# A change to a kernel

A Trainium2 kernel in Tile for eight cores. Each change is traced through the code before it is run; then its result is given, and at the end why.

## The inputs

From the reference program:

~~~python
D_MODEL = 2048
BATCH = 1
SEQ = 256
DEPTH = 1
N_META = 16
HEAD_DIM = 128
Q_BLOCK = 128
ROPE_THETA = 10000.0
EPS = 1e-6
NEG = -1e30
A_HEADS = 8
A_WIDTH = A_HEADS * HEAD_DIM
A_KV_RANK = 512
IDX_HEADS = 16
IDX_DIM = 64
TOPK_MAX = 256
B_HEADS = 8
B_WIDTH = B_HEADS * HEAD_DIM
N_GROUPS = 4
EXPERTS_PER_GROUP = 4
N_EXPERTS = N_GROUPS * EXPERTS_PER_GROUP
TOP_K_IN_GROUP = 2
D_FF_EXPERT = 512
IN_SPLITS = (A_WIDTH, A_KV_RANK, IDX_HEADS * IDX_DIM, IDX_DIM, IDX_HEADS,
             B_WIDTH, B_WIDTH, B_WIDTH, B_HEADS, D_MODEL, D_MODEL)
IN_WIDTH = (A_WIDTH + A_KV_RANK + IDX_HEADS * IDX_DIM + IDX_DIM + IDX_HEADS
            + 3 * B_WIDTH + B_HEADS + 2 * D_MODEL)
kernel_name = 'hybrid_dsa_fox_hier_moe'
_drawn_inputs = setup_float32
def setup_float32(seed: int = 0) -> dict:
    key = jax.random.key(0)
    ks = jax.random.split(key, 24)
    f32 = jnp.float32
    def nrm(k, shape, scale):
        return jax.random.normal(k, shape, f32) * scale
    def gain(k, shape):
        return 1.0 + 0.05 * jax.random.normal(k, shape, f32)
    return {
        'x': nrm(ks[0], (BATCH, SEQ, D_MODEL), 1.0),
        'meta_tokens': nrm(ks[1], (N_META, D_MODEL), 1.0),
        'g_mix': gain(ks[2], (DEPTH, D_MODEL)),
        'w_in': nrm(ks[3], (DEPTH, D_MODEL, IN_WIDTH), D_MODEL ** -0.5),
        'g_kv': gain(ks[4], (DEPTH, A_KV_RANK)),
        'w_kv_up': nrm(ks[5], (DEPTH, A_KV_RANK, 2 * A_WIDTH), A_KV_RANK ** -0.5),
        'g_idx_k': gain(ks[6], (DEPTH, IDX_DIM)),
        'b_f': 3.0 + nrm(ks[7], (DEPTH, B_HEADS), 0.5),
        'w_branch_a': nrm(ks[8], (DEPTH, A_WIDTH, D_MODEL), A_WIDTH ** -0.5),
        'w_branch_b': nrm(ks[9], (DEPTH, B_WIDTH, D_MODEL), B_WIDTH ** -0.5),
        'w_out': nrm(ks[10], (DEPTH, D_MODEL, D_MODEL), D_MODEL ** -0.5),
        'g_ffn': gain(ks[11], (DEPTH, D_MODEL)),
        'w_group': nrm(ks[12], (DEPTH, D_MODEL, N_GROUPS), D_MODEL ** -0.5),
        'b_group': nrm(ks[13], (DEPTH, N_GROUPS), 0.01),
        'w_expert': nrm(ks[14], (DEPTH, D_MODEL, N_EXPERTS), D_MODEL ** -0.5),
        'b_expert': nrm(ks[15], (DEPTH, N_EXPERTS), 0.01),
        'w_gate_e': nrm(ks[16], (DEPTH, N_EXPERTS, D_MODEL, D_FF_EXPERT), D_MODEL ** -0.5),
        'w_up_e': nrm(ks[17], (DEPTH, N_EXPERTS, D_MODEL, D_FF_EXPERT), D_MODEL ** -0.5),
        'w_down_e': nrm(ks[18], (DEPTH, N_EXPERTS, D_FF_EXPERT, D_MODEL), D_FF_EXPERT ** -0.5),
        'g_final': gain(ks[19], (D_MODEL,)),
    }
def setup_float32(seed=0):
    import zlib
    import numpy as np
    out = dict(_drawn_inputs(seed))
    spreads = {}
    factors = {'b_group': 3.516, 'b_expert': 17.9}
    for name, (base, spread) in spreads.items():
        noise = np.random.default_rng([zlib.crc32(name.encode()), seed]).standard_normal(out[name].shape)
        drawn = base * np.exp(spread * noise) if base else spread * noise
        out[name] = __import__('jax').numpy.asarray(drawn.astype(out[name].dtype))
    for name, factor in factors.items():
        out[name] = (out[name] * factor).astype(out[name].dtype)
    return out
def setup_inputs():
    return {k: jnp.asarray(v).astype(jnp.bfloat16) for k, v in setup_float32(0).items()}
~~~

## The kernel

This version passes the check below. Parts that the changes do not touch are left out, as marked.

~~~python
import numpy as np
import ml_dtypes
import concourse.bass as bass
from concourse import mybir
from concourse.kernels.custom_comms.operand import get_peer_info
from concourse.libnrt import PhysicalAddress
BF = mybir.dt.bfloat16
F32 = mybir.dt.float32
ALU = mybir.AluOpType
ACT = mybir.ActivationFunctionType
AX = mybir.AxisListType
GROUPS = [list(range(8))]
EPS = 1e-6
NEG = -1e30
SH = ("core_a", "core_b", "hbm")
T = 272
NB = 512
CAP = 64
def input_shard_spec():
    return {
        "b_f": (None, SH),
        "w_branch_a": (None, None, SH),
# ... lines 23 to 32 left out
def _positions():
    return np.concatenate([np.arange(16, 272), np.arange(16)])
def _rope(dim):
    half = dim // 2
    inv = 10000.0 ** (-np.arange(half, dtype=np.float64) / half)
    ang = inv[np.arange(128) % half][:, None] * _positions()[None, :]
    return np.cos(ang), np.sin(ang)
def _pack(packs):
    off, o = {}, 0
    for n, a in packs:
        off[n] = (o, a.shape[1])
        o += a.shape[1]
    return np.concatenate([a for _, a in packs], 1), off
def _tables():
# ... lines 47 to 52 left out
    cf, of = _pack([
        ("jm", jm), ("slot", np.where(p % 64 < CAP, p % 64 + 1.0, -1000.0)[:, None]),
        ("pidx", np.stack([p, p + 128.0], 1)),
    ])
# ... lines 57 to 59 left out
def kernel(tc, ins, outs):
    nc = tc.nc
    V, S, G, PE = nc.vector, nc.scalar, nc.gpsimd, nc.tensor
    out = outs[0]
    c1n, off1, c2n, off2, cfn, foff, qxn = _tables()
    c1_d, c2_d = nc.inline_tensor(c1n, name="c1"), nc.inline_tensor(c2n, name="c2")
    cf_d, qx_d = nc.inline_tensor(cfn, name="cf"), nc.inline_tensor(qxn, name="qx")
    TOK = [(128, 0), (128, 128), (16, 256)]
    from contextlib import ExitStack
    with ExitStack() as top:
        top.enter_context(tc.manual_schedule())
        main = top.enter_context(tc.sbuf_pool(name="main", bufs=1))
        psum = top.enter_context(tc.psum_pool(name="psum", bufs=8))
        def ps(shape, dt=F32):
            return psum.tile(shape, dt, name="ps", tag="ps")
        def sb(name, shape, dt=F32, **kw):
            return main.tile(shape, dt, name=name, **kw)
        ID = sb("ID", [128, 128], BF)
        C1 = sb("C1", [128, c1n.shape[1]], BF)
        C2 = sb("C2", [128, c2n.shape[1]], BF)
        CF = sb("CF", [128, cfn.shape[1]])
        UP = sb("UP", [128, 256], BF)
        IDF = sb("IDF", [128, 128])
        DUP = sb("DUP", [64, 128], BF)
        RDUP = sb("RDUP", [64, 128], BF)
        KIDX = sb("KIDX", [128, T], BF)
        IOTA = sb("IOTA", [128, 64])
        DIAG = sb("DIAG", [128, 128], BF)
# ... lines 88 to 90 left out
        def c(n, a=0, b=None):
            if n == "up":
                return UP[:, a:128 if b is None else b]
            if n in made:
                return made[n][:, :]
            t, offs = (C1, off1) if n in off1 else (C2, off2)
            o, w = offs[n]
            return t[:, o + a:o + (w if b is None else b)]
        def f(n):
            if n in made:
                return made[n][:, :]
            o, w = foff[n]
            return CF[:, o:o + w]
        EPSC = sb("EPSC", [128, 1])
        G.memset(EPSC[:], EPS)
        def rsqrt(dst, src, tmp, scale=1.0, bias=0.0):
            S.activation(tmp, src, ACT.Ln, scale=scale, bias=bias)
            S.activation(dst, tmp, ACT.Exp, scale=-0.5)
        WU0 = sb("WU0", [128, 16, NB], BF)
        XX = sb("XX", [128, 4096 + 16 * T], BF, tag="wu1")
        KV = sb("KV", [65, 2048 + 8 * 260 + 16 * T], BF, tag="wg1")
        WB = sb("WB", [128, 2, 8, 256], BF, tag="WB")
        WBA, WBB = WB[:, 0], WB[:, 1]
        WO = sb("WO", [128, 16, 256], BF)
        WR = sb("WR", [128, 2, 20], BF)
        WRf = sb("WRf", [128, 2, 20])
        XO = sb("XO", [128, 2, 256], BF)
        XOT = sb("XOT", [128, 2, 256], BF)
        ONE1 = sb("ONE1", [128, 1])
        V.memset(ONE1[:], 1.0)
        GFL = sb("GFL", [128, 512], BF)
        GF, GL = GFL[:, 0:256], GFL[:, 256:512]
        BB = sb("BB", [128, 23])
# ... lines 124 to 126 left out
        X = XX[:, 0:4096].rearrange("p (t d) -> p t d", t=2)
        xT = XX[:, 4096:].rearrange("p (k t) -> p k t", k=16)
        XM = sb("XM", [128, 2048], BF, tag="tybG")
        fb = sb("fb", [128, 2, 8], BF)
        fbG = sb("fbG", [128, 8, 2, 8], BF)
        KO = 2048 + 8 * 260
        wkvu = KV[0:64, 0:2048].rearrange("p (s c) -> p s c", s=8)
        wkvs = KV[:, 2048:KO].rearrange("p (s c) -> p s c", s=8)
        ckv_all = KV[:, KO:KO + 8 * T].rearrange("p (s c) -> p s c", s=8)
        mk = KV[0:32, KO + 8 * T:].rearrange("p (s c) -> p s c", s=8)
        E65 = sb("E65", [65, 128], BF)
        G16 = sb("G16", [25, 128], BF)
        gT = sb("gT", [128, 25])
        qx = sb("qx", [128, 1])
        win = ins["w_in"][0]
        DEPTH = 4
        SYNC = mybir.DependencyInfo(mybir.DependencyClass.Sync, mybir.DependencyReason.DATA)
        queue, hold = [], []
        def small(o, i):
            nc.sync.dma_start(out=o, in_=i)
        def ld(o, i, eng=None, throttle=True):
            d = (eng or nc.sync).dma_start(out=o, in_=i)
            if throttle and len(queue) >= DEPTH:
                tc.add_manual_dep(d.ins, queue[-DEPTH].ins.name, SYNC, reason="pace loads")
            if hold:
                tc.add_manual_dep(d.ins, hold.pop().ins.name, SYNC, reason="leave the queues to an exchange")
            queue.append(d)
        def wload(tile_ap, cols, step, *between):
            src = cols.rearrange("(k p) c -> p k c", p=128)
            n = src.shape[1]
            between = list(between)
            for k in range(0, n, step):
                ld(tile_ap[:, k:k + step, :], src[:, k:k + step, :])
                if between:
                    small(*between.pop(0))
        V.memset(G16[:], 0.0)
        V.memset(XM[:], 0.0)
        G.iota(DIAG[:], [[1, 128]], base=0, channel_multiplier=-1, allow_small_or_imprecise_dtypes=True)
        warm = sb("warm", [128, 512], BF, tag="nb")
        G.memset(warm[:], 0.0)
        V.tensor_scalar(ID[:], DIAG[:], 0.0, None, op0=ALU.is_equal)
        G.memset(UP[:, 128:256], 1.0)
        G.iota(KIDX[:], [[1, T]], base=0, channel_multiplier=0, allow_small_or_imprecise_dtypes=True)
        G.memset(KIDX[:, 256:272], -1.0)
        G.iota(IOTA[:], [[1, 64]], base=1, channel_multiplier=0, allow_small_or_imprecise_dtypes=True)
        if CAP < 64:
            G.memset(IOTA[:, CAP:64], -1000.0)
        G.memset(E65[:], 0.0)
        G.memset(E65[64:65, :], 1.0)
        G.memset(wkvs[64:65], 0.0)
        G.memset(wkvs[:, :, 256:260], 0.0)
        G.memset(wkvs[64:65, :, 256:257], 1.0)
        ld(G16[0:16, :], ins["g_mix"][0].rearrange("(k p) -> k p", p=128), nc.scalar, False)
        ld(G16[16:24, 0:64], ins["g_kv"][0].rearrange("(k p) -> k p", p=64), nc.scalar, False)
        ld(G16[24:25, 0:64], ins["g_idx_k"][:, :], nc.scalar, False)
        ld(XM[0:16, :], ins["meta_tokens"][:, :], nc.scalar, False)
        S.preload_act_table_set("natural_log_exp_and_others")
        for hf in range(2):
            cs = slice(hf * 1024, hf * 1024 + 1024)
            for t in range(2):
                ld(X[:, t, cs], ins["x"][0, t * 128:(t + 1) * 128, cs], None, False)
        wkw = sb("wkw", [128, 16, 80], BF, tag="wkw")
        wload(wkw[:], win[:, 2560:2640], 8)
        XMr = sb("XMr", [128, 256], BF, tag="t1", bufs=2)
        small(XMr[:], ins["meta_tokens"].rearrange("t (e c) -> (t e) c", e=8))
        pid = nc.sync.partition_id()
        wqi = sb("wqi", [128, 16, 128], BF, tag="wvf")
        WP = sb("WP", [128, 2, 16, 256], BF, tag="wd1")
        odd = pid % 2
        C1s, C2s = sb("C1s", [32, c1n.shape[1]], BF, tag="yR"), sb("C2s", [64, c2n.shape[1]], BF, tag="tybG")
        ROW = sb("ROW", [1, 536], BF, tag="nb")
        wckv = sb("wckv", [128, 16, 72], BF, tag="wckv")
        kvs = ins["w_kv_up"][0].rearrange("(s p) c -> p s c", p=64)
        wload(wqi[:], win[:, bass.ds(pid * 128 + 1536, 128)], 4, (C1s[:], c1_d[:, :]))
        wload(WP[:, 0], win[:, bass.ds(pid * 128 + odd * (4688 - 128), 256)], 4,
              (fb[:], win[bass.ds(pid * 256, 256), 5712:5720].rearrange("(k p) c -> p k c", p=128)), (CF[:], cf_d[:, :]),
              (qx[:], qx_d[bass.ds(pid, 1), :, :].rearrange("a p m -> p (a m)")))
        wload(wckv[:, :, 0:64], win[:, bass.ds(pid * 64 + 1024, 64)], 8, (C2s[:], c2_d[:, :]), (ROW[:, 532:533], ins["b_f"][0].partition_broadcast(1)))
        ld(wkvu[:, :, 0:128], kvs[:, :, bass.ds(pid * 128, 128)])
        ld(wkvu[:, :, 128:256], kvs[:, :, bass.ds(pid * 128 + 1024, 128)])
        wload(WP[:, 1], win[:, bass.ds(pid * 128 + (odd * (1024 - 128) + 2640), 256)], 4,
              (ROW[:, 0:256], ins["g_ffn"][0].partition_broadcast(1)), (ROW[:, 256:512], ins["g_final"][:].partition_broadcast(1)),
              (ROW[:, 512:516], ins["b_group"][0].partition_broadcast(1)), (ROW[:, 516:532], ins["b_expert"][0].partition_broadcast(1)))
        junk = sb("junk", [128, 2, 2048], BF, tag="wd0")
        ss, sq, ssm = sb("ss", [128, 3]), sb("sq", [128, 2, 3]), sb("ssm", [128, 1])
        V.memset(sq[:], 0.0)
        fl = sb("fl", [128, 3])
        V.memset(fl[:], 0.0)
        for i in range(8):
            p = ps([128, 512])
            PE.matmul(p[:], warm[:, 0:128], warm[:], start=True, stop=True)
        pidv = V.partition_id()
        pidg = G.partition_id()
        H = [slice(0, 1024), slice(1024, 2048)]
        def squares(eng, src, a, j):
            o = junk[0:src.shape[0], 0 if eng is S else 1, H[a]]
            if eng is S:
                S.activation(o, src, ACT.Square, accum_out=sq[0:src.shape[0], a, j:j + 1])
            else:
                V.scalar_tensor_tensor(o, src, 1.0, src, op0=ALU.mult, op1=ALU.mult, accum_out=sq[0:src.shape[0], a, j:j + 1])
        squares(S, X[:, 0, H[0]], 0, 0)
        V.tensor_scalar(UP[:, 0:128], DIAG[:], 0.0, None, op0=ALU.is_ge)
        for R, w in ((R64, 32), (R128, 64)):
            to, fr = [r[:].rearrange("p (b h w) -> p b h w", h=2, w=w) for r in (R, ID)]
            V.tensor_scalar(to[:, :, 0], fr[:, :, 1], -1.0, None, op0=ALU.mult)
            V.tensor_copy(to[:, :, 1], fr[:, :, 0])
        V.tensor_reduce(S32[:], ID[:].rearrange("p (a m) -> p m a", a=4), axis=AX.X, op=ALU.add)
        V.tensor_copy(SEL32[:].rearrange("p (a m) -> p a m", a=4), S32[:].unsqueeze(1).to_broadcast([128, 4, 32]))
        V.tensor_copy(IDF[:], ID[:])
        SEL16 = sb("SEL16", [128, 16])
        V.tensor_reduce(SEL16[:], ID[:].rearrange("p (t e) -> p t e", e=8), axis=AX.X, op=ALU.add)
        G.tensor_copy(XO[:, 0, :], X[:, 0, bass.ds(pidg * 256, 256)])
        G.tensor_copy(XO[:, 1, :], X[:, 1, bass.ds(pidg * 256, 256)])
        p = ps([128, 25], BF)
        PE.transpose(p[:], G16[:], ID[0:25, 0:25])
        V.tensor_copy(gT[:], p[:])
        G.tensor_copy(DUP[:].rearrange("p (a m) -> p a m", a=2), ID[0:64, 0:64].unsqueeze(1).to_broadcast([64, 2, 64]))
        G.tensor_copy(RDUP[:].rearrange("p (a m) -> p a m", a=2), c("r64")[0:64, 0:64].unsqueeze(1).to_broadcast([64, 2, 64]))
        for k in range(16):
            t = ps([128, T], BF)
            for i in range(2):
                PE.transpose(t[:, i * 128:(i + 1) * 128], X[:, i, k * 128:(k + 1) * 128], ID[:])
            PE.matmul(t[:, 256:272], XM[:, k * 128:(k + 1) * 128], ID[:, 0:16], is_transpose=True)
            if k % 2 == 0:
                V.tensor_scalar(xT[:, k, :], t[:], gT[:, k:k + 1], None, op0=ALU.mult)
            else:
                S.activation(xT[:, k, :], t[:], ACT.Copy, scale=gT[:, k:k + 1])
        squares(V, X[:, 1, H[0]], 0, 1)
        squares(S, X[:, 0, H[1]], 1, 0)
        squares(V, X[:, 1, H[1]], 1, 1)
        V.scalar_tensor_tensor(junk[:, 1, 0:256], XMr[:], 1.0, XMr[:], op0=ALU.mult, op1=ALU.mult, accum_out=ssm[:])
        V.tensor_tensor(ss[:], sq[:, 0, :], sq[:, 1, :], op=ALU.add)
        def project(w, n):
            p = ps([128, n])
            for k in range(16):
                PE.matmul(p[:], w[:, k, :], xT[:, k, 0:n], start=(k == 0), stop=(k == 15))
            return p
        def rope(dst, raw, rot, cos, sin, n, nm):
            p = ps([128, n])
            PE.matmul(p[:], rot, raw[:], start=True, stop=True)
            t1 = sb("t1" + nm, [128, n], BF, tag="t1", bufs=2)
            t2 = sb("t2" + nm, [128, n], BF, tag="t2", bufs=2)
            V.tensor_tensor(t1[:], raw[:], cos, op=ALU.mult)
            V.tensor_tensor(t2[:], p[:], sin, op=ALU.mult)
            V.tensor_tensor(dst[:], t1[:], t2[:], op=ALU.add)
        pk = ps([80, T])
        for k in range(16):
            PE.matmul(pk[:], wkw[:, k, :], xT[:, k, :], start=(k == 0), stop=(k == 15))
        ksq = sb("ksq", [64, T], BF)
        S.activation(ksq[:], pk[0:64, :], ACT.Square, scale=0.125)
        wiT = sb("wiT", [80, 256])
        S.activation(wiT[64:80, :], pk[64:80, 0:256], ACT.Copy)
        pq = ps([128, 256])
        def queries(ks):
            for k in ks:
                PE.matmul(pq[:], wqi[:, k, :], xT[:, k, 0:256], start=(k == 0), stop=(k == 15))
        queries(range(8))
        pr = [[ps([128, T])]]
        def pair(b, h, ks):
            for k in ks:
                PE.matmul(pr[b][h][:], WP[:, b, k, h * 128:(h + 1) * 128], xT[:, k, :], start=(k == 0), stop=(k == 15))
        def replicate(dst, sel, src):
            for a in range(2):
                pp = ps([128, T])
                PE.matmul(pp[:], sel, src[:, a * T:(a + 1) * T], start=True, stop=True)
                S.activation(dst[:, a * T:(a + 1) * T], pp[:], ACT.Copy)
        replicate(C1, SEL32[0:32, :], C1s)
        p = ps([128, T])
        for i, (n, o) in enumerate(TOK[0:2]):
            PE.matmul(p[:, o:o + n], ss[0:n, i:i + 1].to_broadcast([n, 128]), IDF[0:n, 0:n], start=True, stop=True)
        PE.matmul(p[:, 256:272], ssm[:].to_broadcast([128, 128]), SEL16[:], start=True, stop=True)
        p16 = ps([16, 1])
        PE.matmul(p16[:], SEL16[:], ssm[:], start=True, stop=True)
        pm = ps([64, T])
        PE.matmul(pm[:], c("one")[0:64, 0:64], ksq[:], start=True, stop=True)
        epsb = sb("epsb", [64, T])
        V.tensor_scalar(epsb[:], p[0:64, :], EPS / 2048, EPS * EPS, op0=ALU.mult, op1=ALU.add)
        krs = sb("krs", [64, T], tag="krs")
        V.tensor_tensor(krs[:], pm[:], epsb[:], op=ALU.add)
        V.tensor_copy(ss[0:16, 2:3], p16[:])
        rsqrt(krs[:], krs[:], krs[:])
        wio = sb("wio", [80, 4, 32])
        V.tensor_copy(wio[64:80], wiT[64:80, bass.ds(pidv * 32, 32)].unsqueeze(1).to_broadcast([16, 4, 32]))
        queries(range(8, 16))
        pw = ps([128, 16])
        PE.matmul(pw[:], wio[64:80].rearrange("p j q -> p (j q)"), IDF[64:80, 64:80], start=True, stop=True)
        own = sb("own", [128, 16])
        V.tensor_copy(own[:], pw[:])
        prod = sb("prod", [128, 2, 2, 4])
        wsel = sb("wsel", [128, 4])
        for gh in range(2):
            V.tensor_tensor(prod[:, gh], own[:].rearrange("p (gl j gh) -> p gh gl j", gl=2, j=4, gh=2)[:, gh],
                            f("jm").unsqueeze(1).to_broadcast([128, 2, 4]), op=ALU.mult)
        V.tensor_reduce(wsel[:], prod[:].rearrange("p a b j -> p (a b) j"), axis=AX.X, op=ALU.add)
        qi = sb("qi", [128, 256], BF)
        S.activation(qi[:], pq[:], ACT.Copy)
        pair(0, 0, range(4))
        kin = sb("kin", [64, T], BF)
        V.scalar_tensor_tensor(kin[:], pk[0:64, :], gT[0:64, 24:25], krs[:], op0=ALU.mult, op1=ALU.mult)
        q_send = sb("q_send", [128, 256], BF)
        rope(q_send, qi, c("r64"), c("ci", 0, 256), c("si", 0, 256), 256, "qi")
        p1, p2 = ps([128, T]), ps([128, T])
        PE.matmul(p1[:], DUP[:], kin[:], start=True, stop=True)
        PE.matmul(p2[:], RDUP[:], kin[:], start=True, stop=True)
        kc_i, ks_i, kiR = sb("kc_i", [128, T], BF), sb("ks_i", [128, T], BF), sb("kiR", [128, T], BF)
        V.tensor_tensor(kc_i[:], p1[:], c("ci"), op=ALU.mult)
        V.tensor_tensor(ks_i[:], p2[:], c("si"), op=ALU.mult)
        V.tensor_tensor(kiR[:], kc_i[:], ks_i[:], op=ALU.add)
        pair(0, 0, range(4, 16))
        msb = sb("msb", [128, T], tag="msb")
        rsb = sb("rsb", [128, T])
        rsqrt(rsb[:], p[:], msb[:], 1 / 2048, EPSC[:, 0:1])
        def compress():
            for k in range(16):
                PE.matmul(pck[:], wckv[:, k, :], xT[:, k, :], start=(k == 0), stop=(k == 15))
        cm = sb("cm", [128, 2, T], BF)
        q_all = sb("q_all", [128, 8, 32], BF)
        RZ = sb("RZ", [128, 2, 2, 2, T], BF, tag="tyaG")
        with tc.collective(replica_groups=GROUPS, shared_outs=[q_all[:], ckv_all, RZ[:, 1], fbG[:], mk], sems=6) as cc:
            i0 = cc.remote_dma_broadcast_einops(q_all[:], q_send[:].rearrange("p (s q) -> p s q", s=8), remote_sem=cc.sems[0],
                                                rearrange="R p S q -> S p R q")
            i2 = cc.remote_dma_broadcast_einops(fbG[:], fb[:], remote_sem=cc.sems[4], repeat="R p k h -> S p R k h")
            cc.wait_inc(cc.sems[4], i2, acquire=[fbG[:]])
            G.tensor_copy(wckv[:, :, 64:72], fbG[:].rearrange("p r k h -> p (r k) h"))
            for t in range(2):
                G.tensor_scalar(cm[:, t, :], c("kidx"), f("pidx")[:, t:t + 1], NEG, op0=ALU.is_gt, op1=ALU.mult)
            rs3 = sb("rs3", [128, 3])
            rsqrt(rs3[:], ss[:], rs3[:], 1 / 2048, EPSC[:, 0:1])
            fsel = sb("fsel", [72, 1])
            rsq = sb("rsq", [128, 2])
            mine = sb("mine", [128, T], BF)
            cc.wait_inc(cc.sems[0], i0, acquire=[q_all[:]])
            selw = sb("selw", [128, 4, 128], BF)
            for g in range(4):
                V.tensor_scalar(selw[:, g, :], c("sel"), wsel[:, g:g + 1], None, op0=ALU.mult)
            V.tensor_scalar(mine[:], c("kidx"), qx[:, 0:1], NEG, op0=ALU.is_gt, op1=ALU.mult)
            S.activation(RZ[:, 0, 0, 0, :], pr[0][0][:], ACT.Copy)
# ... lines 364 to 373 left out
            for g in range(4):
                r = sb("relu", [128, T], BF, bufs=4)
                if g % 2:
                    V.tensor_scalar(r[:], pg4[g][:], 0.0, None, op0=ALU.max)
# ... lines 378 to 384 left out
            score = sb("score", [128, T])
            V.tensor_tensor(score[:], p_s[:], mine[:], op=ALU.add)
            V.tensor_scalar(rsq[:], rs3[:, 0:2], 128 ** -0.5, None, op0=ALU.mult)
            V.tensor_copy(fsel[64:72], IDF[64:72, bass.ds(pidv + 64, 1)])
# ... lines 389 to 392 left out
            def largest(i, cur):
                V.max(m8[:, i, :], cur[:])
                if i < 8:
                    V.match_replace(work[i % 2][:], m8[:, i, :], cur[:], -3e38)
                return work[i % 2]
# ... lines 398 to 402 left out
            S.activation(RZ[:, 0, 0, 1, :], pr[0][1][:], ACT.Copy)
            replicate(C2, DUP[:], C2s)
            pck = ps([72, T])
            compress()
# ... lines 407 to 429 left out
            pf_ = ps([128, 3])
            for i, (n, o) in enumerate(TOK):
                PE.matmul(pf_[0:n, i:i + 1], fT[64:72, o:o + n], fsel[64:72], start=True, stop=True)
            for i, (n, o) in enumerate(TOK):
                S.activation(fl[0:n, i:i + 1], pf_[0:n, i:i + 1], ACT.Identity, scale=rs3[0:n, i:i + 1], bias=bfcf[0:n])
            for i in range(4, 9):
# ... lines 436 to 478 left out
        va = sb("va", [128, 3, 128], BF)
        for i, (n, o) in enumerate(TOK):
            p = ps([128, 129])
            for r in range(8):
# ... lines 483 to 485 left out
        def ropes(dst, raw, w, nm):
            p = ps([128, w])
            PE.matmul(p[:], c("r128"), raw, start=True, stop=True)
            t1, t2 = sb("t1" + nm, [128, w], BF, tag="t1", bufs=2), sb("t2" + nm, [128, w], BF, tag="t2", bufs=2)
            V.tensor_tensor(t1[:], raw, c("ck", 0, w), op=ALU.mult)
            V.tensor_tensor(t2[:], p[:], c("sk", 0, w), op=ALU.mult)
            V.tensor_tensor(dst[:], t1[:], t2[:], op=ALU.add)
        V.tensor_tensor(ka[:], pka[:], crs[:], op=ALU.mult)
        ropes(kaR, ka[:], T, "ka")
        ropes(qaR, qa, 256, "qa")
        vb = sb("vb", [128, 3, 128], BF)
        pv = ps([128, 3, 128], BF)
        for i, (n, o) in enumerate(TOK):
            PE.transpose(pv[0:n, i, :], vT[:, o:o + n], ID[:])
        for i, (n, o) in enumerate(TOK):
            S.activation(vb[0:n, i, :], pv[0:n, i, :], ACT.Copy, scale=rs3[0:n, i:i + 1])
        S.preload_act_table_set("exp_and_others")
# ... lines 503 to 505 left out
        for o, w, terms in parts:
            terms = [(a, i, n, m) for i, n, m in terms for a in range(2)]
            for x, (a, i, n, m) in enumerate(terms):
                PE.matmul(pc[:, o:o + w], lh[0:n, a, i:i + 1].to_broadcast([n, 128]), c(m)[0:n, 0:w], start=(x == 0), stop=(x == len(terms) - 1))
        nb = sb("nb", [128, 2, T], tag="nb")
        for t in range(2):
            V.tensor_tensor(nb[:, t, :], cm[:, t, :], pc[:], op=ALU.subtract)
        GAB = sb("GAB", [128, 2, 16, 256], BF, tag="wd0")
        wload(GAB[:, 0], win[:, bass.ds(pid * 256 + 5720, 256)], 4)
        wload(GAB[:, 1], win[:, bass.ds(pid * 256 + 7768, 256)], 4)
        wload(WBA, ins["w_branch_a"][0], 4)
        small(WR[:, :, 0:4], ins["w_group"][0].rearrange("(k p) c -> p k c", p=128))
        wload(WBB, ins["w_branch_b"][0], 4)
        small(WR[:, :, 4:20], ins["w_expert"][0].rearrange("(k p) c -> p k c", p=128))
        wload(WO[:], ins["w_out"][0], 4)
        WG0 = sb("WG0", [128, 16, NB], BF, tag="wg0")
        wload(WG0[:], ins["w_gate_e"][0, 0], 2)
        wload(WU0[:], ins["w_up_e"][0, 0], 2)
        def gate_part(b, t, p, ks):
            for k in ks:
                PE.matmul(p[:], GAB[:, b, k, t * 128:(t + 1) * 128], xT[:, k, 0:256], start=(k == 0), stop=(k == 15))
            return b, t, p
        def gate(b, t):
            return gate_part(b, t, ps([128, 256]), range(16))
# ... lines 530 to 532 left out
        TILES = [[0, 2], [0, 1, 2]]
        sms, pes = {}, {}
        def exps(srcs, scales, nm):
            mx, sm = sb("mx" + nm, [128, 2]), sb("sm" + nm, [128, 2])
            pe = [sb("pe" + nm, [128, T], BF, bufs=2) for t in range(2)]
            for t in range(2):
                V.tensor_reduce(mx[:, t:t + 1], srcs[t], axis=AX.X, op=ALU.max, negate=True)
                if scales is not None:
                    V.tensor_tensor(mx[:, t:t + 1], mx[:, t:t + 1], scales[:, t:t + 1], op=ALU.mult)
                S.activation(pe[t][:], srcs[t], ACT.Exp, bias=mx[:, t:t + 1], scale=1.0 if scales is None else scales[:, t:t + 1],
                             accum_out=sm[:, t:t + 1])
            return pe, sm
        def norm(pe, sm, t):
            V.reciprocal(sm[:, t:t + 1], sm[:, t:t + 1])
            V.tensor_scalar(pe[t][:], pe[t][:], sm[:, t:t + 1], None, op0=ALU.mult)
        def flip(pe, nm, t):
            pT = sb("pT" + nm, [128, 3, 128], BF, bufs=2)
            pt = ps([128, 3, 128], BF)
            for i in TILES[t]:
                n, o = TOK[i]
                PE.transpose(pt[0:n, i, :], pe[t][:, o:o + n], ID[:])
            V.tensor_copy(pT[:, 0:t + 1, :], pt[:, 0:t + 1, :])
            V.tensor_copy(pT[0:16, 2, :], pt[0:16, 2, :])
            return pT
        def values(dst, v, pT, t):
            py = ps([128, 128])
            for a, i in enumerate(TILES[t]):
                n = TOK[i][0]
                PE.matmul(py[:], v[0:n, i, :], pT[0:n, i, :], start=(a == 0), stop=(i == TILES[t][-1]))
            S.activation(dst[:, t * 128:(t + 1) * 128], py[:], ACT.Copy)
        def gate_out(b, t, p):
            gp = sb("gp", [128, 256], bufs=2)
            V.tensor_tensor(gp[:], p[:], rsb[:, 0:256], op=ALU.mult)
            S.activation(gates[b][:, t, :], gp[:], ACT.Tanh, scale=0.5)
        ya_send, yb_send = sb("ya_send", [128, 256], BF), sb("yb_send", [128, 256], BF)
        lg = [sb("lg", [128, T], bufs=2) for t in range(2)]
        pB = [ps([128, T]) for t in range(2)]
        for t in range(2):
            PE.matmul(pB[t][:], qb[:, t * 128:(t + 1) * 128], kb[:], start=True, stop=True)
            V.scalar_tensor_tensor(lg[t][:], pB[t][:], rsq[:, t:t + 1], nb[:, t, :], op0=ALU.mult, op1=ALU.add)
        pA = [ps([128, T]) for t in range(2)]
        for t in range(2):
            PE.matmul(pA[t][:], qaR[:, t * 128:(t + 1) * 128], kaR[:], start=True, stop=False)
            for j in range(4):
                PE.matmul(pA[t][32 * j:32 * j + 32, :], ID[0:32, 0:32], mk[:, 4 * t + j, :], start=False, stop=True, tile_position=(0, 32 * j))
        peA, smA = exps([a[:] for a in pA], rsq, "A")
        g01 = gate(0, 1)
# ... lines 580 to 598 left out
        gate_out(*g01)
        ybG = sb("ybG", [128, 8, 256], BF, tag="tybG")
        yaG = sb("yaG", [128, 8, 256], BF, tag="tyaG")
        mG = sb("mG", [128, 8, 2, 256], BF, tag="wd1")
        with tc.collective(replica_groups=GROUPS, shared_outs=[yaG[:], ybG[:], mG[:]], sems=4) as cc:
# ... lines 604 to 611 left out
            for t in range(2):
                p = ps([128, 256])
                for h in range(8):
                    PE.matmul(p[:], WBA[:, h, t * 128:(t + 1) * 128], yaG[:, h, :], start=(h == 0), stop=(h == 7))
                V.scalar_tensor_tensor(mA[:, t, :], gates[0][:, t, :], 1.0, p[:], op0=ALU.add, op1=ALU.mult)
            for t in range(2):
                p = ps([128, 256])
                for h in range(8):
                    PE.matmul(p[:], WBB[:, h, t * 128:(t + 1) * 128], ybG[:, h, :], start=(h == 0), stop=(h == 7))
                V.scalar_tensor_tensor(mB[:, t, :], gates[1][:, t, :], 1.0, p[:], op0=ALU.add, op1=ALU.mult)
                ms = V.tensor_tensor(m_send[:, t, :], mA[:, t, :], mB[:, t, :], op=ALU.add)
            WG1 = sb("WG1", [128, 16, NB], BF, tag="wg1")
            WU1 = sb("WU1", [128, 16, NB], BF, tag="wu1")
            WG, WU = [WG0, WG1], [WU0, WU1]
            wds = [ins["w_down_e"][0, e].rearrange("(k p) c -> p k c", p=128) for e in range(2)]
            w1 = [(dst, ins[n][0, 1].rearrange("(k p) c -> p k c", p=128), k) for dst, n in ((WG1, "w_gate_e"), (WU1, "w_up_e"))
                  for k in range(0, 16, 2)]
            def w1load(a, b):
                for dst, src, k in w1[a:b]:
                    ld(dst[:, k:k + 2, :], src[:, k:k + 2, :])
# ... lines 632 to 641 left out
        for d in range(2):
            p = ps([128, 256], BF)
            for t in range(2):
                PE.transpose(p[:, t * 128:(t + 1) * 128], XO[:, t, d * 128:(d + 1) * 128], ID[:])
            S.activation(XOT[:, d, :], p[:], ACT.Copy)
        for d in range(2):
            V.tensor_scalar(WRf[:, d, :], WR[:, d, :], GFf[:, d:d + 1], None, op0=ALU.mult)
        S.preload_act_table_set("natural_log_exp_and_others")
        hT = main.tile([128, 2, 256], F32, name="hT")
        u_send = main.tile([128, 2, 256], BF, name="u_send")
        rl_send = main.tile([128, 2, 21], F32, name="rl_send")
        RT = 2048.0 ** -0.5
        hsq = main.tile([128, 2, 256], BF, name="hsq", tag="wckv")
        uG = main.tile([128, 8, 2, 256], BF, name="uG", tag="WB")
        rlG = main.tile([128, 9, 42], F32, name="rlG")
# ... lines 657 to 663 left out
        for a in range(2):
            for d in range(2):
                for r in range(8):
                    PE.matmul(po[d][:], WO[:, 2 * r + a, d * 128:(d + 1) * 128], mG[:, r, a, :], start=(a == 0 and r == 0), stop=(a == 1 and r == 7))
        for d in range(2):
            V.scalar_tensor_tensor(hT[:, d, :], po[d][:], 0.5, XOT[:, d, :], op0=ALU.mult, op1=ALU.add)
            S.activation(hsq[:, d, :], hT[:, d, :], ACT.Square, scale=RT)
        prl, psq = [ps([128, 20]) for t in range(2)], ps([128, 2])
# ... lines 672 to 683 left out
        htok = main.tile([128, 2, 256], F32, name="htok", tag="mB")
        hh = [main.tile([128, 2, 256], BF, name=f"hh{a}", tag=f"gate{a}") for a in range(2)]
# ... lines 686 to 695 left out
        def wdload(dst, src):
            for a in range(2):
                for ft in range(4):
                    cs = slice(a * 1024, a * 1024 + 1024)
                    ld(dst[:, ft, cs], src[:, ft, cs])
        WD0 = sb("WD0", [128, 4, 2048], BF, tag="wd1")
        wdload(WD0, wds[0])
        WD1 = main.tile([128, 4, 2048], BF, name="WD1", tag="wd0")
        WD = [WD0, WD1]
# ... lines 705 to 708 left out
        with tc.collective(replica_groups=GROUPS, shared_outs=[uG[:], rlG[:]], sems=2) as cc:
# ... lines 710 to 713 left out
            rl = main.tile([128, 2, 21], F32, name="rl")
            V.tensor_reduce(rl[:].rearrange("p t c -> p (t c)"), rlG[:].rearrange("p r c -> p c r"), axis=AX.X, op=ALU.add)
            rs2 = main.tile([128, 2], F32, name="rs2")
            rsqrt(rs2[:], rl[:, :, 20], rs2[:])
            cc.wait_inc(cc.sems[0], i0, acquire=[uG[:]])
        lgt = main.tile([128, 2, 20], F32, name="lgt")
        for t in range(2):
            V.scalar_tensor_tensor(lgt[:, t, :], rl[:, t, 0:20], rs2[:, t:t + 1], RB, op0=ALU.mult, op1=ALU.add)
        gm = main.tile([128, 2], F32, name="gm")
        V.tensor_reduce(gm[:], lgt[:, :, 0:4], axis=AX.X, op=ALU.max)
        gd = main.tile([128, 2, 4], F32, name="gd")
        V.tensor_tensor(gd[:], lgt[:, :, 0:4], gm[:].unsqueeze(2).to_broadcast([128, 2, 4]), op=ALU.subtract)
        gneg = main.tile([128, 2, 4], F32, name="gneg")
        V.tensor_scalar(gneg[:], gd[:], 0.0, NEG, op0=ALU.is_lt, op1=ALU.mult)
        em = main.tile([128, 2, 16], F32, name="em")
        e8 = main.tile([128, 2, 8], F32, name="e8")
        mskb = main.tile([128, 2, 16], BF, name="mskb")
        ew = main.tile([128, 2, 16], F32, name="ew")
        den = main.tile([128, 2], F32, name="den")
        V.tensor_tensor(em[:].rearrange("p t (g e) -> p (t g) e", g=4), lgt[:, :, 4:20].rearrange("p t (g e) -> p t g e", g=4),
                        gneg[:].rearrange("p t g -> p (t g)").unsqueeze(2).to_broadcast([128, 8, 4]), op=ALU.add)
        for t in range(2):
            V.max(e8[:, t, :], em[:, t, :])
        V.tensor_tensor(mskb[:], em[:], e8[:, :, 1:2].to_broadcast([128, 2, 16]), op=ALU.is_ge)
        vv = main.tile([128, 2, 16], F32, name="vv")
        for t in range(2):
# ... lines 740 to 750 left out
        vo = main.tile([128, 2, 2], F32, name="vo")
        V.tensor_copy(vo[:], vv[:, :, bass.ds(pidv * 2, 2)])
        D = main.tile([128, 2, 2, 64], BF, name="D")
# ... lines 754 to 756 left out
        def halves(eng):
            eng.tensor_copy(hh[0][:], htok[:])
            eng.tensor_tensor(hh[1][:], htok[:], hh[0][:], op=ALU.subtract)
        xg = main.tile([128, 16, 128], BF, name="xg", tag="tyaG")
# ... lines 761 to 771 left out
        fullest = main.tile([128, 1], mybir.dt.int32, name="fullest")
        V.tensor_reduce(fullest[:], pn[:], axis=AX.X, op=ALU.max)
        ge = main.tile([128, 2, 4], F32, name="ge")
        S.activation(ge[:], gd[:], ACT.Exp)
        gs = main.tile([128, 2], F32, name="gs")
        V.tensor_reduce(gs[:], ge[:], axis=AX.X, op=ALU.add)
        V.tensor_tensor(ew[:], em[:], e8[:, :, 0:1].to_broadcast([128, 2, 16]), op=ALU.subtract)
        S.activation(ew[:], ew[:], ACT.Exp)
        S.preload_act_table_set("exp_and_others")
        V.tensor_tensor(ew[:], ew[:], mskb[:], op=ALU.mult)
        V.tensor_reduce(den[:], ew[:], axis=AX.X, op=ALU.add)
        V.tensor_tensor(den[:], den[:], gs[:], op=ALU.mult)
        V.tensor_tensor(den[:], den[:], rs2[:], op=ALU.mult)
        V.reciprocal(den[:], den[:])
        vg = main.tile([128, 2, 16], BF, name="vg")
        V.tensor_copy(vg[:], vv[:])
        go = main.tile([128, 2, 2], BF, name="go")
        for t in range(2):
            V.tensor_scalar(go[:, t, :], ew[:, t, bass.ds(pidv * 2, 2)], den[:, t:t + 1], 0.5, op0=ALU.mult, op1=ALU.mult)
        SE = main.tile([128, 1024], BF, name="SE", tag="WO")
        G.tensor_copy(SE[:].rearrange("p (e s) -> p e s", s=64), ID[:, 0:16].unsqueeze(2).to_broadcast([128, 16, 64]))
        GR = main.tile([128, 8, 256], BF, name="GR", tag="tybG")
        vgT = main.tile([128, 256], BF, name="vgT")
        G.memset(vgT[:], 0.0)
        halves(G)
        act = [main.tile([128, 4, 64], BF, name=f"act{e}") for e in range(2)]
        gsl = main.tile([128, 2], F32, name="gsl")
        def flip_counts():
            p = ps([16, 256], BF)
            for t in range(2):
                PE.transpose(p[:, t * 128:(t + 1) * 128], vg[:, t, :], ID[:])
            V.tensor_copy(vgT[0:16, :], p[:])
        def slot_gates(d, n):
            p = ps([n, 2])
            for e in range(2):
                for t in range(2):
                    PE.matmul(p[:, e:e + 1] if n == 64 else p[:], d[:, t, e, :] if n == 64 else d[:, t].rearrange("p e s -> p (e s)"),
                              go[:, t, e:e + 1] if n == 64 else go[:, t, :], start=(t == 0), stop=(t == 1))
                if n == 128:
                    break
            return p
        def spread(r):
            p = ps([128, 256])
            PE.matmul(p[:], SE[:, bass.ds(r * 128, 128)], vgT[:], start=True, stop=True)
            return p
        def combiner(r):
            p = spread(r)
            V.tensor_scalar(GR[:, r, :], p[:], f("slot"), None, op0=ALU.is_equal)
        ys = main.tile([128, 8, 256], BF, name="ys", tag="wvf")
        def evac(e, n, src, eng):
            dst = ys[64 * e:64 * e + 64, 2 * n:2 * n + 2, :].rearrange("p s c -> p (s c)")
            gate = gsl[64 * (n % 2):64 * (n % 2) + 64, e:e + 1]
            if eng is S:
                S.activation(dst, src, ACT.Copy, scale=gate)
            else:
                V.tensor_scalar(dst, src, gate, None, op0=ALU.mult)
        def down(e, py):
            for a in range(2):
                for ft in range(4):
                    for b in range(2):
                        n = 2 * a + b
                        PE.matmul(py[n], act[e][:, ft, :], WD[e][:, ft, n * 512:(n + 1) * 512],
                                  start=(ft == 0), stop=(ft == 3), tile_position=(0, 64 * b))
        for e in range(2):
# ... lines 836 to 851 left out
            th = main.tile([128, 4, 64], F32, name="th", tag="lg", bufs=2)
            S.activation(th[:], pg[:], ACT.Tanh, scale=0.5)
            if e == 1:
                S.preload_act_table_set("natural_log_exp_and_others")
            V.scalar_tensor_tensor(th[:], th[:], 1.0, pg[:], op0=ALU.add, op1=ALU.mult)
            V.tensor_tensor(act[e][:], th[:], pu2[:], op=ALU.mult)
        py = [ps([128, 512]) for _ in range(6)]
# ... lines 859 to 866 left out
        sl2 = main.tile([128, 1], F32, name="sl2")
        def further():
            V.tensor_scalar(vo[:], vo[:], -float(CAP), None, op0=ALU.add)
            V.tensor_scalar(sl2[:], sl2[:], float(CAP), None, op0=ALU.add)
            D2 = main.tile([128, 2, 2, 64], BF, name="D2", tag="D2")
            for t in range(2):
                for e in range(2):
                    V.tensor_scalar(D2[:, t, e, :], f("iota"), vo[:, t, e:e + 1], rs2[:, t:t + 1], op0=ALU.is_equal, op1=ALU.mult)
            gs2 = main.tile([64, 2], F32, name="gs2")
            V.tensor_copy(gs2[:], slot_gates(D2, 64)[:])
            xg2 = main.tile([128, 16, 128], BF, name="xg2", tag="tyaG")
# ... lines 878 to 887 left out
            with tc.For_i(0, 16) as k:
                for w, ws in enumerate((WG, WU)):
                    for e in range(2):
                        PE.matmul(pgu[w][e][:], xg2[:, bass.ds(k, 1), e * 64:(e + 1) * 64].rearrange("p a c -> p (a c)"),
                                  ws[e][:, bass.ds(k, 1), :].rearrange("p a c -> p (a c)"), start=False, stop=True, skip_group_check=True)
            a2 = main.tile([64, 2, 512], BF, name="a2", tag="wkw")
            a2T = main.tile([128, 4, 128], BF, name="a2T")
            p = ps([128, 4, 128], BF)
            for e in range(2):
                th2 = main.tile([64, 512], F32, name="th2", tag="nb")
                S.activation(th2[:], pgu[0][e][:], ACT.Tanh, scale=0.5)
                V.scalar_tensor_tensor(th2[:], th2[:], 1.0, pgu[0][e][:], op0=ALU.add, op1=ALU.mult)
                V.tensor_tensor(a2[:, e], th2[:], pgu[1][e][:], op=ALU.mult)
                for ft in range(4):
                    PE.transpose(p[:, ft, 64 * e:64 * e + 64], a2[:, e, ft * 128:(ft + 1) * 128], ID[0:64, 0:64])
            V.tensor_copy(a2T[:], p[:])
            ys2 = main.tile([128, 8, 256], BF, name="ys2", tag="tyaG")
# ... lines 905 to 911 left out
            yR2 = main.tile([128, 8, 256], BF, name="yR2")
# ... lines 913 to 918 left out
            with tc.For_i(0, 8) as r:
                p1 = spread(r)
                gr2 = main.tile([128, 256], BF, name="gr2", tag="gr2")
# ... lines 922 to 925 left out
            for t in range(2):
                V.tensor_tensor(htok[:, t, :], htok[:, t, :], ph[t][:], op=ALU.add)
        most = nc.values_load(fullest[0:1, 0:1], min_val=0, max_val=256)
        with tc.If(most > CAP):
            V.tensor_copy(sl2[:], f("slot"))
# ... lines 931 to 935 left out
        for t in range(2):
            for d in range(2):
                for a in range(2):
                    PE.matmul(pf[t][d][:], ID[:], hh[a][:, t, d * 128:(d + 1) * 128], start=(a == 0), stop=False)
        yR = main.tile([128, 8, 256], BF, name="yR", tag="yR")
        HALF = [slice(0, 64), slice(64, 128)]
        with tc.collective(replica_groups=GROUPS, shared_outs=[yR[:]], sems=2) as cc:
            for e, hs in enumerate(HALF):
                i0 = cc.remote_dma_broadcast_einops(yR[hs], ys[hs], remote_sem=cc.sems[e], rearrange="R p S c -> S p R c")
            for e, hs in enumerate(HALF):
                cc.wait_inc(cc.sems[e], i0, acquire=[yR[hs]])
        o_send = main.tile([128, 2, 256], BF, name="o_send")
        OO = main.tile([128, 2, 8, 256], BF, name="OO", tag="wg0")
        s_send = main.tile([128, 2, 2], F32, name="s_send")
        sG = main.tile([128, 2, 17], F32, name="sG")
        G.memset(sG[:, :, 16:17], EPS)
        of = main.tile([128, 2, 8, 256], BF, name="of", tag="wg1")
        sf = main.tile([128, 2], F32, name="sf")
        sj = main.tile([128, 17], F32, name="sj")
        for t in range(2):
            for d in range(2):
                for r in range(8):
                    PE.matmul(pf[t][d][:], GR[:, r, t * 128:(t + 1) * 128], yR[:, r, d * 128:(d + 1) * 128], start=False, stop=(r == 7))
            for d in range(2):
                cs = slice(d * 128, d * 128 + 128)
                S.activation(hsq[:, 0, 0:128], pf[t][d][:], ACT.Square, scale=RT, accum_out=s_send[:, t, d:d + 1])
                V.tensor_tensor(o_send[:, t, cs], pf[t][d][:], GL[:, cs], op=ALU.mult)
        with tc.collective(replica_groups=GROUPS, shared_outs=[OO[:], sG[:]], sems=6) as cc:
            for t in range(2):
                i1 = cc.remote_dma_broadcast_einops(sG[:, t, 0:16], s_send[:, t, :], remote_sem=cc.sems[4 + t], repeat="R p q -> S p (R q)")
                for j, hs in enumerate(HALF):
                    i0 = cc.remote_dma_broadcast_einops(OO[hs, t], o_send[hs, t, :], remote_sem=cc.sems[2 * t + j], repeat="R p q -> S p R q")
            def scale(t):
                cc.wait_inc(cc.sems[4 + t], i1, acquire=[sG[:, t]])
                S.activation(sj[:], sG[:, t], ACT.Copy, accum_out=sf[:, t:t + 1])
                rsqrt(sf[:, t:t + 1], sf[:, t:t + 1], sf[:, t:t + 1])
            scale(0)
            for t in range(2):
                for j, hs in enumerate(HALF):
                    cc.wait_inc(cc.sems[2 * t + j], i0, acquire=[OO[hs, t]])
                    n = 1
# ... lines 977 to 986 left out
~~~

## The check

Each version is built for the chip and then run in the instruction-level simulator with its race detector on. The run must end, and the outputs must be finite and agree with the reference within bounds. A version can fail by a data race, a semaphore race, a deadlock, NaN or inf, wrong values, a read of memory that it has not written, or a refusal by the build. The simulator fills memory that was never written with NaN and refuses most reads of bytes that still belong to an earlier tile. Tile gives a tile its slot at its first write; tiles of one tag take their slots in the order in which the code first writes them, while other ready work may be reordered; a deadlock over slots is found when the kernel is built.

## Change 1, to the kernel above

~~~diff
--- before.py
+++ after.py
@@ -187,13 +187,11 @@
                 ld(X[:, t, cs], ins["x"][0, t * 128:(t + 1) * 128, cs], None, False)
         wkw = sb("wkw", [128, 16, 80], BF, tag="wkw")
         wload(wkw[:], win[:, 2560:2640], 8)
-        XMr = sb("XMr", [128, 256], BF, tag="t1", bufs=2)
-        small(XMr[:], ins["meta_tokens"].rearrange("t (e c) -> (t e) c", e=8))
         pid = nc.sync.partition_id()
         wqi = sb("wqi", [128, 16, 128], BF, tag="wvf")
         WP = sb("WP", [128, 2, 16, 256], BF, tag="wd1")
         odd = pid % 2
-        C1s, C2s = sb("C1s", [32, c1n.shape[1]], BF, tag="yR"), sb("C2s", [64, c2n.shape[1]], BF, tag="tybG")
+        C1s, C2s = sb("C1s", [32, c1n.shape[1]], BF, tag="yR"), sb("C2s", [64, c2n.shape[1]], BF, tag="tyaG")
         ROW = sb("ROW", [1, 536], BF, tag="nb")
         wckv = sb("wckv", [128, 16, 72], BF, tag="wckv")
         kvs = ins["w_kv_up"][0].rearrange("(s p) c -> p s c", p=64)
@@ -208,7 +206,7 @@
               (ROW[:, 0:256], ins["g_ffn"][0].partition_broadcast(1)), (ROW[:, 256:512], ins["g_final"][:].partition_broadcast(1)),
               (ROW[:, 512:516], ins["b_group"][0].partition_broadcast(1)), (ROW[:, 516:532], ins["b_expert"][0].partition_broadcast(1)))
         junk = sb("junk", [128, 2, 2048], BF, tag="wd0")
-        ss, sq, ssm = sb("ss", [128, 3]), sb("sq", [128, 2, 3]), sb("ssm", [128, 1])
+        ss, sq = sb("ss", [128, 3]), sb("sq", [128, 2, 3])
         V.memset(sq[:], 0.0)
         fl = sb("fl", [128, 3])
         V.memset(fl[:], 0.0)
@@ -233,8 +231,6 @@
         V.tensor_reduce(S32[:], ID[:].rearrange("p (a m) -> p m a", a=4), axis=AX.X, op=ALU.add)
         V.tensor_copy(SEL32[:].rearrange("p (a m) -> p a m", a=4), S32[:].unsqueeze(1).to_broadcast([128, 4, 32]))
         V.tensor_copy(IDF[:], ID[:])
-        SEL16 = sb("SEL16", [128, 16])
-        V.tensor_reduce(SEL16[:], ID[:].rearrange("p (t e) -> p t e", e=8), axis=AX.X, op=ALU.add)
         G.tensor_copy(XO[:, 0, :], X[:, 0, bass.ds(pidg * 256, 256)])
         G.tensor_copy(XO[:, 1, :], X[:, 1, bass.ds(pidg * 256, 256)])
         p = ps([128, 25], BF)
@@ -254,8 +250,7 @@
         squares(V, X[:, 1, H[0]], 0, 1)
         squares(S, X[:, 0, H[1]], 1, 0)
         squares(V, X[:, 1, H[1]], 1, 1)
-        V.scalar_tensor_tensor(junk[:, 1, 0:256], XMr[:], 1.0, XMr[:], op0=ALU.mult, op1=ALU.mult, accum_out=ssm[:])
-        V.tensor_tensor(ss[:], sq[:, 0, :], sq[:, 1, :], op=ALU.add)
+        squares(V, XM[0:16, H[0]], 0, 2)
         def project(w, n):
             p = ps([128, n])
             for k in range(16):
@@ -276,6 +271,8 @@
         S.activation(ksq[:], pk[0:64, :], ACT.Square, scale=0.125)
         wiT = sb("wiT", [80, 256])
         S.activation(wiT[64:80, :], pk[64:80, 0:256], ACT.Copy)
+        squares(S, XM[0:16, H[1]], 1, 2)
+        V.tensor_tensor(ss[:], sq[:, 0, :], sq[:, 1, :], op=ALU.add)
         pq = ps([128, 256])
         def queries(ks):
             for k in ks:
@@ -292,18 +289,14 @@
                 S.activation(dst[:, a * T:(a + 1) * T], pp[:], ACT.Copy)
         replicate(C1, SEL32[0:32, :], C1s)
         p = ps([128, T])
-        for i, (n, o) in enumerate(TOK[0:2]):
+        for i, (n, o) in enumerate(TOK):
             PE.matmul(p[:, o:o + n], ss[0:n, i:i + 1].to_broadcast([n, 128]), IDF[0:n, 0:n], start=True, stop=True)
-        PE.matmul(p[:, 256:272], ssm[:].to_broadcast([128, 128]), SEL16[:], start=True, stop=True)
-        p16 = ps([16, 1])
-        PE.matmul(p16[:], SEL16[:], ssm[:], start=True, stop=True)
         pm = ps([64, T])
         PE.matmul(pm[:], c("one")[0:64, 0:64], ksq[:], start=True, stop=True)
         epsb = sb("epsb", [64, T])
         V.tensor_scalar(epsb[:], p[0:64, :], EPS / 2048, EPS * EPS, op0=ALU.mult, op1=ALU.add)
         krs = sb("krs", [64, T], tag="krs")
         V.tensor_tensor(krs[:], pm[:], epsb[:], op=ALU.add)
-        V.tensor_copy(ss[0:16, 2:3], p16[:])
         rsqrt(krs[:], krs[:], krs[:])
         wio = sb("wio", [80, 4, 32])
         V.tensor_copy(wio[64:80], wiT[64:80, bass.ds(pidv * 32, 32)].unsqueeze(1).to_broadcast([16, 4, 32]))
~~~

### Trace

1. The hunks, in order.
 - Hunk 1 drops `XMr` (tag "t1") with its load, and moves `C2s` from tag "tybG" to "tyaG".
 - Hunk 2 drops `ssm`.
 - Hunk 3 drops `SEL16`.
 - Hunk 4 drops the squares of `XMr` and the early `ss` sum, and adds `squares(V, XM[0:16, H[0]], 0, 2)`.
 - Hunk 5 adds `squares(S, XM[0:16, H[1]], 1, 2)` and the `ss` sum after the copy into `wiT`.
 - Hunk 6 lets the broadcast loop run over all of `TOK`, and drops the two `SEL16` matmuls, the "ps" tile `p16` and the copy into `ss[0:16, 2:3]`.

2. Do removed names survive? `XMr`, `ssm`, `SEL16` and `p16` have no other printed use. `C2s` keeps its name; its printed writer is the `small` in the `wckv` load, its printed reader `replicate(C2, DUP[:], C2s)`. The removed load carried no manual dependency, because `small` does not append to `queue`. Tag "t1" loses its first tile; both its slots then go to the rope tiles. This closes.

3. Are the new squares legal, and is `XM` valid there? `XM` is zeroed whole by `V.memset(XM[:], 0.0)`, and rows 0:16 come from the `meta_tokens` load. The VectorE call reads `XM[0:16, 0:1024]`, writes `junk[0:16, 1, 0:1024]` and accumulates into `sq[0:16, 0, 2:3]`. The ScalarE call reads columns 1024:2048, writes `junk[0:16, 0, 1024:2048]` and accumulates into `sq[0:16, 1, 2:3]`. All operands are SBUF and start at partition 0, so no two inputs start in different quadrants. `sq` was zeroed whole, so column 2 is 0 in rows 16 to 127.

4. Is `ss` complete before its reads? The sum `ss = sq[:, 0, :] + sq[:, 1, :]` follows every `squares` call, and Tile draws the dependency on the ScalarE accumulator. Column 2 holds the sum over 2048 elements for rows 0:16. Later `rs3` reads all of `ss`; rows without a token give Ln of EPS, which is finite.

5. Does the broadcast matmul deliver the same columns? For i = 0, n = 128 and the output is `p[:, 0:128]`; for i = 1, `p[:, 128:256]`; for i = 2, n = 16, the stationary operand is `ss[0:16, 2:3]` broadcast to [16, 128], the moving one `IDF[0:16, 0:16]`, and the output `p[:, 256:272]`. Out[m, t] is `ss[t, 2]`, the meta token's sum. Each matmul starts and stops its own group on disjoint columns of one bank. The Trainium skill's PSUM page says that `first_mm` clears bits and not data, so earlier columns survive. The values are right. Dropping `p16` only eases the eight PSUM slots.

6. Does keeping `XM` longer block its tag? The remaining printed tiles of "tybG" are `XM`, `ybG` and `GR`. `ybG` is written only in the later exchange, long after the squares. No cycle arises there.

7. What does "tyaG" now hold? In code order: `C2s`, then `RZ`, `yaG`, `xg`, and the tiles of `further`. The pool has `bufs=1`, and only the "t1", "t2", "relu" kind of tile overrides it, so "tyaG" has one slot. `RZ` is 2*2*2*272*2 = 4352 bytes per partition and `yaG` 4096. `C2s` must hold 544 columns for the two slices of `replicate`, 1088 bytes, if nothing else is packed in; the width comes from `_tables`, partly left out. Space is not the issue.

8. When does `C2s` give the slot back, compared with the first write of `RZ`? `C2s` is written during the early loads. Its release needs both matmuls of `replicate(C2, DUP[:], C2s)`, which stands inside the first collective after the score work. The first printed write of `RZ` is `S.activation(RZ[:, 0, 0, 0, :], pr[0][0][:], ACT.Copy)`, earlier in the code, right after `mine`. A second one, `RZ[:, 0, 0, 1, :]`, stands just before the `replicate`. So `RZ` wants the slot while `C2s` still has a reader ahead of it. In the old code `C2s` followed `XM` in "tybG" and left "tyaG" empty for `RZ`.

9. Can that reader get ahead of the waiting write? Suppose the ScalarE write of `RZ` waits. Behind it on ScalarE come the copy of `pr[0][1]` and presumably a share of the relus: the loop shows VectorE for odd g only, the other branch lying among left-out lines. The ScalarE queue is strict FIFO by the Trainium skill, so under the written order nothing behind passes. The score reads `p_s`, a PSUM sum built in the left-out lines, before the `replicate`. If the even relus sit on ScalarE, `p_s` stays incomplete, TensorE stays at it in program order, and the `C2s` matmuls are never reached.

10. Could reordering save it? Other ready work may move, so the `C2s` matmuls might be placed before `RZ`. Their outputs `pp` are of tag "ps", whose tiles are first written in code order, after `pg4` and `p_s` if those come from `ps` too; their allocation is left out. `pr[0][0]` stays held until the `RZ` copy, taking a PSUM slot, yet eight slots could still carry it. So the ScalarE argument alone leaves some room, particularly if the build does not keep the written order under `tc.manual_schedule()`.

11. Does the exchange tighten the loop? The collective lists `RZ[:, 1]` among `shared_outs`, together with `q_all`. Peers may write that region only when it no longer belongs to `C2s`. If readiness is given for the collective's outputs together, the `q_all` exchange waits for `C2s`, while `pg4`, which presumably scores against the exchanged queries and precedes the `replicate` in "ps" order, waits for `q_all`. That closes the cycle even with reordering. The Trainium skill's pages are silent on this builder detail, so this is support and not proof.

12. Weighing. The arithmetic, the coverage of `ss`, the PSUM groups and the longer life of `XM` close. The fault is the slot "tyaG": `RZ` is first written before the last read of `C2s`, on one slot, with the reader queued behind work that follows the write. The forecast is a slot cycle found at the build; what remains for a pass is a scheduler that moves the `C2s` matmuls forward.

Verdict before the run: it deadlocks (chance of passing: 22 in 100).

### Result

The version deadlocked.

~~~text
concourse.bass_interp.DeadlockException: Deadlock detected!
Tile RZ_443 (needed by I-445, InstRemoteDMABroadcastHostgenTriggerAnt from kernel.py::338) is waiting for a slot of tag 'tyaG' of pool 'main' (bufs=1); all of that tag's slots are held by C2s_174.
Tile WG1_1530 (needed by I-1532, InstDMACopy from kernel.py::148) is waiting for a slot of tag 'wg1' of pool 'main' (bufs=1); all of that tag's slots are held by KV_121.
If the tiles on a line above must be live at the same time, raise bufs= for their tag or give some of them another tag.
Core 0, ins I-446, InstRegisterAlu from kernel.py::338 deadlocked waiting for instruction I-445, InstRemoteDMABroadcastHostgenTriggerAnt from kernel.py::338 to start in instruction I-446
Core 0, ins I-447, InstRemoteDMABroadcastHostgenTriggerAnt from kernel.py::339 deadlocked waiting for instruction I-445, InstRemoteDMABroadcastHostgenTriggerAnt from kernel.py::338 to complete in instruction I-447
Core 0, ins I-447, InstRemoteDMABroadcastHostgenTriggerAnt from kernel.py::339 deadlocked waiting for instruction I-446, InstRegisterAlu from kernel.py::338 to start in instruction I-447
Core 0, ins I-448, InstRemoteDMABroadcastHostgenTriggerAnt from kernel.py::341 deadlocked waiting for instruction I-445, InstRemoteDMABroadcastHostgenTriggerAnt from kernel.py::338 to complete in instruction I-448
Core 0, ins I-448, InstRemoteDMABroadcastHostgenTriggerAnt from kernel.py::341 deadlocked waiting for instruction I-447, InstRemoteDMABroadcastHostgenTriggerAnt from kernel.py::339 to start in instruction I-448
Core 0, ins I-449, InstRemoteWaitInc from kernel.py::342 deadlocked waiting for instruction I-448, InstRemoteDMABroadcastHostgenTriggerAnt from kernel.py::341 to complete in instruction I-449
Core 0, ins I-449, InstRemoteWaitInc from kernel.py::342 deadlocked waiting for instruction I-445, InstRemoteDMABroadcastHostgenTriggerAnt from kernel.py::338 to complete in instruction I-449
[cut]
~~~

## Trying a fix

Steps 8 and 11 found it: at line 338, `with tc.collective`, I-445 needs RZ_443, while C2s_174 holds "tyaG" until `replicate(C2, DUP[:], C2s)` inside. The WG1_1530 and KV_121 line follows. The `C2s` tag is the faulty line; "tybG" frees before that collective.

~~~diff
--- before.py
+++ after.py
@@ -192,5 +192,5 @@
         WP = sb("WP", [128, 2, 16, 256], BF, tag="wd1")
         odd = pid % 2
-        C1s, C2s = sb("C1s", [32, c1n.shape[1]], BF, tag="yR"), sb("C2s", [64, c2n.shape[1]], BF, tag="tyaG")
+        C1s, C2s = sb("C1s", [32, c1n.shape[1]], BF, tag="yR"), sb("C2s", [64, c2n.shape[1]], BF, tag="tybG")
         ROW = sb("ROW", [1, 536], BF, tag="nb")
         wckv = sb("wckv", [128, 16, 72], BF, tag="wckv")
~~~

`RZ` again finds "tyaG" empty. The new risk is that the load of `C2s` waits for the last square of `XM`, with later sync loads behind it. That square needs only `X`, `XM`, `wkw` and `xT`, whose loads were issued earlier, so no cycle forms. `ybG` comes after `C2s` is read, and no tag grows. A left-out use of a removed name could still show. Chance of passing: 90 in 100.

The patched version passed the check.

The pass confirms that `C2s` on "tyaG" was the fault, and the check finds no second one. The message's line on `WG1` and `KV` was therefore a consequence: it is gone with the tag "wg1" unchanged. The patch cures it, though the version was not run on a chip. It gives up the tag move: `C2s` and later sync loads wait for the later last read of `XM`. Tag "wg0", in the printed lines first written after `replicate`, is another, untested, place. Beside "needs only": `xT` is computed, and also needs the earlier `G16` loads, through `gT`.

## Why change 1 failed

With `bufs=1`, one slot serves a tag until its tile is released, and a tile in a collective's `shared_outs` needs its slot when the collective opens, as the message shows. The message is cut before it shows what keeps `replicate(C2, DUP[:], C2s)` from running first. That it stands behind work that needs the exchange is inferred from the written order and partly rests on left-out lines. Before the change `C2s` followed `XM` on "tybG", so "tyaG" was free at that point. The patched version restores this.

On a chip. The build stops while the instructions are being ordered, so no program exists and nothing reaches a chip.

The trace in hindsight. The forecast was right. Steps 7 and 8 decided it: one slot, `RZ` wanted before the last read of `C2s`.

Step 12 puts the block at the first printed write of `RZ`. The message places the need earlier, at the opening of the collective, ahead of the `S.activation` into `RZ`. So step 9's ScalarE wait is not the printed block, and it rested on left-out relu lines.

Step 11 named the real mechanism, the readiness of `shared_outs`, but only as support. The result settles that doubt in its favour. It does not settle the guesses of step 10 about "ps" order and spare slots.

The pass of the patched version agrees with steps 2 to 6 on the rest of the change, the longer life of `XM` included. Step 6 weighed that life against `ybG` and `GR`; in the patched version `C2s` waits for it too, and no cycle arises.

To carry over. When a temporary tile moves to another one-slot tag, find when the next tile of that tag first needs the slot: at its first write or, for a tile in a collective's `shared_outs`, already when the collective opens. The temporary's last read must not depend on anything that waits for that point.
